# A change to a kernel

A Trainium2 kernel in raw Bass. Each change is traced through the code before it is run; then its result is given, and at the end why.

## The inputs

From the reference program:

~~~python
D_MODEL = 1024
BATCH = 1
SEQ = 512
DEPTH = 2
DEC_BATCH = 8
DEC_SEQ = 1
PAST_LEN = 1024
PAGE_SIZE = 128
HEAD_DIM = 64
A_HEADS = 4
A_KV_HEADS = 2
IDX_HEADS = 4
IDX_DIM = 64
TOPK_MAX = 256
B_HEADS = 4
C_HEADS = 4
D_HEADS = 4
D_GROUPS = 2
D_STATE = 128
D_CONV = 4
D_FF = 2816
FFN_CONV = 3
N_BRANCH = 4
ROPE_THETA = 10000.0
Q_BLOCK = 128
CHUNK = 128
EPS = 1e-6
NEG = -1e30
A_Q = A_HEADS * HEAD_DIM
A_KV = A_KV_HEADS * HEAD_DIM
A_IQ = IDX_HEADS * IDX_DIM
B_W = B_HEADS * HEAD_DIM
C_W = C_HEADS * HEAD_DIM
D_W = D_HEADS * HEAD_DIM
D_BC = D_GROUPS * D_STATE
D_CONV_CH = D_W + 2 * D_BC
IN_SPLITS = (A_Q, A_KV, A_KV, A_IQ, IDX_DIM, IDX_HEADS, B_W, B_W, B_W, C_W, C_W, C_W, C_HEADS, C_HEADS, C_W, D_W, D_CONV_CH, D_HEADS, N_BRANCH * D_MODEL)
IN_W = sum(IN_SPLITS)
kernel_name = 'hybrid_dsa_stickbreak_mlstm_ssd_convffn_step'
f32 = jnp.float32
~~~

The reference program's inputs, by name, type and shape:

~~~text
x_prompt: float32 [1, 512, 1024]
x_sample: float32 [8, 1, 1024]
cache_a_k: float32 [2, 80, 128, 2, 64]
cache_a_v: float32 [2, 80, 128, 2, 64]
cache_a_kidx: float32 [2, 80, 128, 64]
cache_b_k: float32 [2, 80, 128, 4, 64]
cache_b_v: float32 [2, 80, 128, 4, 64]
state_c_C: float32 [2, 8, 4, 64, 64]
state_c_n: float32 [2, 8, 4, 64]
state_c_m: float32 [2, 8, 4]
state_d_conv: float32 [2, 8, 3, 768]
state_d_ssm: float32 [2, 8, 4, 64, 128]
state_ffn_conv: float32 [2, 8, 2, 5632]
page_table: int32 [8, 8]
norm_mix_pre: float32 [2, 1024]
norm_mix_post: float32 [2, 1024]
w_in: float32 [2, 1024, 7760]
c_b_i: float32 [2, 4]
c_b_f: float32 [2, 4]
c_norm: float32 [2, 256]
d_conv_w: float32 [2, 4, 768]
d_conv_b: float32 [2, 768]
d_dt_bias: float32 [2, 4]
d_A_log: float32 [2, 4]
d_D: float32 [2, 4]
d_norm: float32 [2, 256]
w_br_a: float32 [2, 256, 1024]
w_br_b: float32 [2, 256, 1024]
w_br_c: float32 [2, 256, 1024]
w_br_d: float32 [2, 256, 1024]
w_out: float32 [2, 1024, 1024]
norm_ffn_pre: float32 [2, 1024]
norm_ffn_post: float32 [2, 1024]
ffn_up: float32 [2, 1024, 5632]
ffn_conv_w: float32 [2, 3, 5632]
ffn_conv_b: float32 [2, 5632]
ffn_down: float32 [2, 2816, 1024]
~~~

## The kernel

This version passes the check below. Parts that the changes do not touch are left out, as marked.

~~~python
import concourse.bass as bass
from concourse import mybir
from contextlib import ExitStack
L = 2
NPR = 512
NSM = 8
TOK = NPR + NSM
HALF = TOK // 2
DM = 1024
KD = DM // 128
DFF = 2816
JF = DFF // 128
NT = NPR // 128
PAGES = 8
PAST = 1024
POOL = 80
HD = 64
TOPK_P = 128
TOPK_S = 256
RING = 4
SLOT = 8 * 128
NEG = -1e30
TAKEN = -3e38
EPS = 1e-6
AQ, AK, AV, IQ, SM, BQ, BK, BV, CQ, CK, CV, CO, DZ, XX, XB, XC = (
    0, 2, 3, 4, 6, 7, 9, 11, 13, 15, 17, 19, 21, 23, 25, 27)
NPROJ = 29
IKD = 29
NF = 31
MERGED = 23
T_SM, T_AV, T_BV, T_CK, T_CV, T_XX, T_XB = -1, 0, 1, 3, 5, 7, 9
TO_TM = [(SM, T_SM), (AV, T_AV), (BV, T_BV), (BV + 1, T_BV + 1), (CK, T_CK), (CK + 1, T_CK + 1),
         (CV, T_CV), (CV + 1, T_CV + 1), (XX, T_XX), (XX + 1, T_XX + 1), (XB, T_XB), (XB + 1, T_XB + 1)]
V_NPRE, V_NPOST, V_FPRE, V_FPOST, V_CN, V_DN, V_DCW, V_DCB = 0, 8, 16, 24, 32, 34, 36, 60
V_FCW, V_FCB, V_D, V_BI, V_BFD, V_AL, V_SBI, V_SBF, V_SBD, V_SAL = 66, 198, 242, 244, 248, 256, 260, 262, 264, 266
NV = 268
S_N, S_M, S_DC, S_FC = 0, 16, 32, 176
NST = 880
C_ID, C_ONE, C_TRI, C_NTRI, C_NONE, C_PERM, C_DUP1, C_DUP2, C_BLK = (128 * i for i in range(9))
C_SEL = 1152
C_SELP = C_SEL + 512
C_SELS = C_SEL
C_AIW = C_SELP + 256
C_EM = C_AIW + 32
C_EB = C_EM + 8
C_SGN = C_EB + 32
C_EPS = C_SGN + 8
C_COS = C_EPS + 1
C_SIN = C_COS + TOK
NC_ = C_SIN + TOK
OFF = [0, 512, 896, 1152]
TRI_W = 1280
K_REC, V_REC = 512, 384
UPS = PAGES // 2
NU = NSM * UPS
class Signal:
    def __init__(self, sem, per):
        self.sem, self.per, self.n = sem, per, 0
    def nth(self, l, k):
        return self.sem, l * self.per + k + 1
    def all(self, l):
        return self.sem, (l + 1) * self.per
def trunk_kernel(nc, x_in, pages, consts, vecs, states, c_state, d_state, k_c, v_c,
                 w_proj, w_gate, w_br, w_out, w_up, w_down,
                 y_out, ka_o, va_o, ki_o, kb_o, vb_o, pc_o, pn_o, pm_o, dconv_o, dconv_s_o, pssm_o,
                 fconv_o, fconv_s_o, sc_o, sn_o, sm_o, sssm_o):
    f32 = mybir.dt.float32
    ALU = mybir.AluOpType
    ACT = mybir.ActivationFunctionType
    AX = mybir.AxisListType.X
    ctx = ExitStack()
    with ctx:
        def sb(name, shape, dt=f32):
            return ctx.enter_context(nc.sbuf_tensor(name, shape, dt))
        signals = []
        def sig(name, per):
            s = Signal(ctx.enter_context(nc.semaphore(name)), per)
            signals.append((name, s))
            return s
        X = sb("X", [128, KD, TOK])
        XN = sb("XN", [128, KD, TOK])
        F = sb("F", [128, NF, TOK])
        TM = sb("TM", [128, 11, NT, 128])
        R = sb("R", [128, RING, SLOT])
        S = sb("S", [128, 5, TOK])
        B1 = sb("B1", [128, TRI_W])
        B2 = sb("B2", [128, TRI_W])
        B3 = sb("B3", [128, TRI_W])
        K = sb("K", [128, NC_])
        V = sb("V", [128, L, NV])
        ST = sb("ST", [128, NST])
        CS = sb("CS", [128, 2, NSM, HD])
        HS = sb("HS", [128, 2, NSM, 128])
        PT = sb("PT", [1, NSM * PAGES], mybir.dt.int32)
        DO = sb("DO", [128, 6, 11])
        FO = sb("FO", [128, 2 * JF, 10])
        RT = sb("RT", [128, NT, 96])
        SMT = sb("SMT", [128, NT, 64])
        NEGA = sb("NEGA", [128, 8])
        SROW = sb("SROW", [128, 512])
        MR = sb("MR", [4, 512])
        ML = sb("ML", [4, 1])
        U4 = sb("U4", [128, NT])
        VU = sb("VU", [128, NT, HD])
        PST = sb("PST", [128, 386])
        M8 = sb("M8", [128, 8])
        MX = sb("MX", [128, 16])
        QI = sb("QI", [64, NSM, 32])
        QA = sb("QA", [128, NSM, 32])
        QB = sb("QB", [128, 2, NSM, 32])
        IWW = sb("IWW", [32, 8])
        DG = sb("DG", [32, 32])
        STM = S[0:8, 2:4, 0:512].rearrange("p a (c d) -> p a c d", d=128)
        SS = sb("SS", [128, 24, 16])
        OS = sb("OS", [128, 32])
        PS = ctx.enter_context(nc.psum_tensor("PS", [128, 8, 512], f32))
        def kc(col, n=128, p0=0, p1=128):
            return K[p0:p1, col:col + n]
        def pair(b):
            return PS[:, b:b + 2, 0:HALF]
        def halves(ap):
            return ap.rearrange("p (a t) -> p a t", a=2)
        ident = kc(C_ID)
        eps = K[:, C_EPS:C_EPS + 1]
        one = K[:, C_ONE:C_ONE + 1]
        loaded = sig("inputs_loaded", 0)
        pt_loaded = sig("page_table_loaded", 0)
        st_loaded = sig("states_loaded", 3 * 16)
        slot_full = [sig(f"slot{i}_full", 0) for i in range(RING)]
        tile_used = sig("tile_used", NPROJ + 2 * NU + 40 + 8 + 44 + 22)
        sq_ready = sig("squares_ready", 32)
        sq_added = sig("squares_added", 32)
        sum_ready = sig("sum_of_squares_ready", 4)
        root_ready = sig("root_ready", 4)
        norm_out = sig("norm_applied", 32)
        proj_out = sig("projection_copied", NPROJ)
        scaled = sig("queries_keys_scaled", 2)
        perm_done = sig("rotated_halves_ready", 7)
# ... lines 139 to 238 left out
        gl_done = sig("gelu_done", JF)
        h_ready = sig("hidden_ready", JF)
        dn_done = sig("down_chunk_done", 8)
        stored = sig("outputs_stored", 0)
        N_STORES = {0: 0}
        act_own = sig("act_own", 0)
        dve_own = sig("dve_own", 0)
        pool_own = sig("pool_own", 0)
        tiles_per = tile_used.per
        FIRST = {"proj": 0, "K": NPROJ, "V": NPROJ + NU, "gate": NPROJ + 2 * NU, "out": NPROJ + 2 * NU + 40,
                 "up": NPROJ + 2 * NU + 48, "down": NPROJ + 2 * NU + 92}
        full_at, at = [], [0] * RING
        for l in range(L):
            for n in range(tiles_per):
                cache = FIRST["K"] <= n < FIRST["gate"]
                at[(l * tiles_per + n) % RING] += 32 if cache else 16
                full_at.append(at[(l * tiles_per + n) % RING])
        def slot(l, n):
            return R[:, (l * tiles_per + n) % RING, :]
        def tile_done(l, n):
            return tile_used.nth(l, n)
        def full(l, n):
            m = l * tiles_per + n
            return slot_full[m % RING].sem, full_at[m]
        block = ctx.enter_context(nc.Block())
        @block.sync
        def _(sp):
            sp.dma_start(PT[:, :], pages).then_inc(pt_loaded.sem, 16)
            for dst, src in ((X[:, :, :], x_in), (K[:, :], consts), (V[:, :, :], vecs)):
                sp.dma_start(dst, src).then_inc(loaded.sem, 16)
            sp.wait_ge(pt_loaded.sem, 16)
            def room(l, n):
                m = l * tiles_per + n
                if m >= RING:
                    sp.wait_ge(tile_used.sem, m - RING + 1)
            def tile(l, n, src, width):
                room(l, n)
                sp.dma_start(slot(l, n)[:, 0:width], src).then_inc(full(l, n)[0], 16)
            for l in range(L):
                if l:
                    sp.wait_ge(stored.sem, N_STORES_UPTO[l - 1])
                sp.dma_start(ST[:, :], states[l]).then_inc(st_loaded.sem, 16)
                sp.dma_start(CS[:, :, :, :], c_state[l]).then_inc(st_loaded.sem, 16)
                sp.dma_start(HS[:, :, :, :], d_state[l]).then_inc(st_loaded.sem, 16)
                for c in range(NPROJ):
                    tile(l, c, w_proj[l, c], 1024)
                for what, rec, src in (("K", K_REC, k_c), ("V", V_REC, v_c)):
                    for u in range(NU):
                        n = FIRST[what] + u
                        room(l, n)
                        for j in range(2):
                            pg = sp.value_load(PT[0:1, 2 * u + j:2 * u + j + 1], min_val=0, max_val=POOL - 1)
                            sp.dma_start(slot(l, n)[:, rec * j:rec * (j + 1)],
                                         src[l, bass.ds(pg, 1)].rearrange("o p c -> (o p) c"))\
                              .then_inc(full(l, n)[0], 16)
                for d in range(KD):
                    for br in range(4):
                        tile(l, FIRST["gate"] + 5 * d + br, w_gate[l, 4 * d + br], 1024)
                    tile(l, FIRST["gate"] + 5 * d + 4, w_br[l, d], 1024)
                for d in range(KD):
                    tile(l, FIRST["out"] + d, w_out[l, d], 1024)
                for j in range(2 * JF):
                    tile(l, FIRST["up"] + j, w_up[l, j], 1024)
                for j in range(JF):
                    tile(l, FIRST["down"] + j, w_down[l, j], SLOT)
            sp.wait_ge(norm_out.sem, L * norm_out.per)
            sp.dma_start(y_out, X[:, :, :]).then_inc(stored.sem, 16)
            sp.wait_ge(stored.sem, N_STORES_UPTO[L])
        @block.tensor
        def _(pe):
            pe.wait_ge(loaded.sem, 48)
            mm = nc.tensor.matmul
            def dense(l, n, bank, rhs, blocks, first, last):
                pe.wait_ge(*full(l, n))
                w = slot(l, n)
                for k, r in enumerate(blocks):
                    for a in range(2):
                        i = mm(PS[:, bank + a, 0:HALF], w[:, k * 128:(k + 1) * 128],
                               rhs(r)[:, a * HALF:(a + 1) * HALF],
                               start=first and k == 0, stop=last and k == len(blocks) - 1)
                return i
            def used(l, n):
                pass
            def norm_sum(l, j):
                pe.wait_ge(*sq_added.nth(l, 8 * j + 7))
                for a in range(2):
                    i = mm(PS[:, 4 + a, 0:HALF], kc(C_ONE), S[:, 2, a * HALF:(a + 1) * HALF], start=True, stop=True)
                i.then_inc(sum_ready.sem, 1)
            def finish(i, s):
                i.then_inc(s.sem, 1)
            for l in range(L):
                norm_sum(l, 0)
                for c in range(NPROJ):
                    pe.wait_ge(*norm_out.nth(l, 7))
                    if c >= 2:
                        pe.wait_ge(*proj_out.nth(l, c - 2))
                    dense(l, c, 2 * (c % 2), lambda r: XN[:, r, :], range(KD), True, True).then_inc(tile_used.sem, 1)
                for i, c in enumerate([AQ, AQ + 1, AK, IQ, IQ + 1, SM, SM]):
                    pe.wait_ge(*proj_out.nth(l, c))
                    if i >= 2:
                        pe.wait_ge(*perm_used.nth(l, i - 2))
                    if i < 2:
                        pe.wait_ge(*root_ready.nth(l, 0))
                    for a in range(2):
                        if i < 5:
                            ins = mm(PS[:, 4 + 2 * (i % 2) + a, 0:HALF], kc(C_PERM),
                                     F[:, c, a * HALF:(a + 1) * HALF], start=True, stop=True)
                        else:
                            ins = mm(PS[:, 4 + 2 * (i % 2) + a, 0:HALF], kc((C_DUP1, C_DUP2)[i - 5], 128, 0, 64),
                                     F[0:64, c, a * HALF:(a + 1) * HALF], start=True, stop=True)
                    finish(ins, perm_done)
                pe.wait_ge(*rope_done.nth(l, 5))
# ... lines 351 to 362 left out
                CIN = SMT[:, :, 16:24]
# ... lines 364 to 478 left out
                    def logits(i, start):
                        return mm(PS[:, 4 + i, 0:NPR - 128 * i], F[r0:r0 + 64, BK + c, 128 * i:128 * i + 128],
                                  F[r0:r0 + 64, BQ + c, 128 * i:NPR], start=start, stop=True)
# ... lines 482 to 530 left out
                for u in range(NU):
                    b, t = divmod(u, UPS)
                    n = FIRST["K"] + u
                    pe.wait_ge(*full(l, n))
                    rec = slot(l, n).rearrange("p (j k c) -> p k j c", j=2, k=4)
                    bank, col = t // 2, 256 * (t % 2)
# ... lines 537 to 547 left out
                    for c in range(2):
                        ins = mm(PS[0:32, 2 + bank, col:col + 256], QB[:, c, b, :], rec[:, 1 + c],
                                 start=st and c == 0, stop=end and c == 1, skip_group_check=True)
                    ins.then_inc(tile_used.sem, 1)
                finish(mm(PS[0:32, 7, 0:8], K[64:68, C_AIW:C_AIW + 32], F[64:68, SM, NPR:TOK],
                          start=True, stop=True), sx_done)
# ... lines 554 to 580 left out
                for u in range(NU):
                    b, t = divmod(u, UPS)
                    n = FIRST["V"] + u
                    pe.wait_ge(*full(l, n))
                    for jj in range(2):
                        j, v0 = 2 * t + jj, V_REC * jj
                        mm(PS[:, 6, 4 * b:4 * b + 4], slot(l, n)[:, v0:v0 + 128],
                           S[:, 2, 32 * j + 4 * b:32 * j + 4 * b + 4], start=j == 0, stop=j == 7)
                        for c in range(2):
                            ins = mm(PS[:, 2 + c, 2 * b:2 * b + 2],
                                     slot(l, n)[:, v0 + 128 + 128 * c:v0 + 256 + 128 * c],
                                     S[:, 3, 32 * j + 4 * b + 2 * c:32 * j + 4 * b + 2 * c + 2],
                                     start=j == 0, stop=j == 7)
                    ins.then_inc(tile_used.sem, 1)
                pe.wait_ge(*sa_out.nth(l, 0))
                for s in (c_out, d_out):
                    pe.wait_ge(*s.nth(l, 1))
                for d in range(KD):
                    nb = FIRST["gate"] + 5 * d + 4
                    for br, o in enumerate((AQ, BQ, CQ, DZ)):
                        q = 4 * d + br
                        if q >= 2:
                            pe.wait_ge(*g_sig.nth(l, q - 2))
                        dense(l, nb - 4 + br, 2 * (q % 2), lambda r: XN[:, r, :], range(KD), True, True)\
                            .then_inc(tile_used.sem, 1)
                    pe.wait_ge(*full(l, nb))
                    for br, o in enumerate((AQ, BQ, CQ, DZ)):
                        q = 4 * d + br
                        if q >= 2:
                            pe.wait_ge(*br_used.nth(l, q - 2))
                        for k in range(2):
                            for a in range(2):
                                ins = mm(PS[:, 4 + 2 * (q % 2) + a, 0:HALF],
                                         slot(l, nb)[:, 256 * br + 128 * k:256 * br + 128 * k + 128],
                                         F[:, o + k, a * HALF:(a + 1) * HALF], start=k == 0, stop=k == 1)
                        finish(ins, tile_used if br == 3 else br_done)
                pe.wait_ge(*br_used.nth(l, 31))
                for d in range(KD):
                    if d >= 2:
                        pe.wait_ge(*sq_ready.nth(l, 8 + d - 2))
                    else:
                        pe.wait_ge(*g_sig.nth(l, 30 + d))
                    dense(l, FIRST["out"] + d, 2 * (d % 2), lambda r: F[:, MERGED + r, :], range(KD), True, True)\
                        .then_inc(tile_used.sem, 1)
                norm_sum(l, 1)
                norm_sum(l, 2)
                pe.wait_ge(*norm_out.nth(l, 23))
                for j in range(2 * JF):
                    if j >= 4:
                        pe.wait_ge(*up_evac.nth(l, j - 4))
                    dense(l, FIRST["up"] + j, 2 * (j % 4), lambda r: XN[:, r, :], range(KD), True, True)\
                        .then_inc(tile_used.sem, 1)
                for d in range(KD):
                    if d >= 2:
                        pe.wait_ge(*sq_ready.nth(l, 24 + d - 2))
                    else:
                        pe.wait_ge(*up_evac.nth(l, 2 * JF - 1))
                        pe.wait_ge(*h_ready.nth(l, JF - 1))
                    for k in range(JF):
                        t, e = divmod(JF * d + k, 8)
                        n = FIRST["down"] + t
                        if e == 0 or k == 0:
                            pe.wait_ge(*full(l, n))
                        for a in range(2):
                            ins = mm(PS[:, 2 * (d % 2) + a, 0:HALF], slot(l, n)[:, 128 * e:128 * e + 128],
                                     F[:, k, a * HALF:(a + 1) * HALF], start=k == 0, stop=k == JF - 1)
                        if k == JF - 1:
                            ins.then_inc(dn_done.sem, 1)
                            if e == 7:
                                pe.wait_ge(*dn_done.nth(l, d))
                                pe.sem_inc(tile_used.sem, 1)
                        elif e == 7:
                            ins.then_inc(tile_used.sem, 1)
                norm_sum(l, 3)
        @block.scalar
        def _(act):
            A = nc.scalar.activation
            def do(ins, s=act_own):
                ins.then_inc(s.sem, 1)
                s.n += 1
                act.wait_ge(s.sem, s.n)
            stores = [0]
            def store(dst, src):
                act.dma_start(dst, src).then_inc(stored.sem, 16)
            act.wait_ge(loaded.sem, 48)
            def squares(l, j, src):
                for k in range(KD):
                    m = 8 * j + k
                    if k >= 2:
                        act.wait_ge(*sq_added.nth(l, m - 2))
                    do(A(S[:, k % 2, :], src(k), ACT.Square), sq_ready)
            def root(l, j):
                act.wait_ge(*sum_ready.nth(l, j))
                do(A(halves(S[:, 3, :]), pair(4), ACT.Sqrt, bias=eps, scale=1.0 / DM), root_ready)
            for l in range(L):
                squares(l, 0, lambda k: X[:, k, :]) if l == 0 else None
                if l:
                    for k in range(KD):
                        act.wait_ge(*norm_out.nth(l - 1, 31))
                        if k >= 2:
                            act.wait_ge(*sq_added.nth(l, k - 2))
                        do(A(S[:, k % 2, :], X[:, k, :], ACT.Square), sq_ready)
                root(l, 0)
                for c in range(NPROJ):
                    act.wait_ge(*tile_done(l, c))
                    do(A(halves(F[:, c, :]), pair(2 * (c % 2)), ACT.Copy), proj_out)
                if l:
                    act.wait_ge(stored.sem, N_STORES_UPTO[l - 1])
                for c in range(7):
                    if c < 6:
                        if c >= 2:
                            pass
                        else:
                            act.wait_ge(*rope_done.nth(l, 5))
# ... lines 695 to 697 left out
                    if c >= 1:
                        act.wait_ge(*cv_done.nth(l, c - 1))
                        do(A(DO[:, c - 1, :], F[:, XX + c - 1, NPR - 3:TOK], ACT.Copy), cv_saved)
                        do(A(F[:, XX + c - 1, :], S[:, (c - 1) % 2, :], ACT.Silu), xbc_ready)
                for i, (src, dst) in enumerate(TO_TM):
# ... lines 703 to 806 left out
                def wide(ap):
                    return ap.rearrange("p (a c) -> p a c", a=2)
                act.wait_ge(*sx_done.nth(l, 0))
                do(A(wide(B3[0:32, 0:1024]), PS[0:32, 4:6, :], ACT.Relu))
                do(A(B3[0:32, 1024:1025], PS[0:32, 6, 0:1], ACT.Relu), sx_relu)
                do(A(wide(B1[0:32, 0:1024]), PS[0:32, 2:4, :], ACT.Copy), sb_zc)
                act.wait_ge(*sx_done.nth(l, 1))
                do(A(wide(B2[0:8, 0:1024]), PS[0:8, 4:6, :], ACT.Copy))
                do(A(B2[0:8, 1024:1025], PS[0:8, 7, 0:1], ACT.Copy), sx_score)
                act.wait_ge(*sb_zt.nth(l, 0))
                do(A(S[:, 1, 0:256], PS[:, 2, 0:256], ACT.Copy))
                do(A(S[:, 0, 0:256], S[:, 1, 0:256], ACT.Abs))
                do(A(S[:, 0, 0:256], S[:, 0, 0:256], ACT.Exp, scale=-1.0))
# ... lines 820 to 822 left out
                act.wait_ge(*sx_bc.nth(l, 0))
                act.wait_ge(*sa_max.nth(l, 0))
                do(A(B1[0:32, 0:1025], B1[0:32, 0:1025], ACT.Exp, bias=MX[0:32, 8:9], scale=0.125,
                     accum_out=MX[0:32, 9:10]), sa_exp)
                act.wait_ge(*sa_tr.nth(l, 0))
                do(A(S[:, 2, 0:256], PS[:, 4, 0:256], ACT.Copy), sa_trc)
                for q in range(32):
                    act.wait_ge(*tile_done(l, FIRST["gate"] + 5 * (q // 4) + q % 4))
                    if q >= 4:
                        act.wait_ge(*br_used.nth(l, q - 4))
                    do(A(halves(S[:, q % 4, :]), pair(2 * (q % 2)), ACT.Sigmoid), g_sig)
                def evac(l, j, done):
                    for d in range(KD):
                        act.wait_ge(*done(d))
                        do(A(halves(XN[:, d, :]), pair(2 * (d % 2)), ACT.Copy))
                        if d >= 2:
                            act.wait_ge(*sq_added.nth(l, 8 * j + d - 2))
                        else:
                            act.wait_ge(*(br_used.nth(l, 31) if j == 1 else h_ready.nth(l, JF - 1)))
                        do(A(halves(S[:, d % 2, :]), pair(2 * (d % 2)), ACT.Square), sq_ready)
                    root(l, j)
                evac(l, 1, lambda d: tile_done(l, FIRST["out"] + d))
                for k in range(KD):
                    act.wait_ge(*norm_out.nth(l, 8 + k))
                    if k >= 2:
                        act.wait_ge(*sq_added.nth(l, 16 + k - 2))
                    do(A(S[:, k % 2, :], X[:, k, :], ACT.Square), sq_ready)
                root(l, 2)
                for j in range(JF):
                    for g in range(2):
                        m = 2 * j + g
                        ch = g * JF + j
                        act.wait_ge(*tile_done(l, FIRST["up"] + m))
                        if m >= 2:
                            act.wait_ge(*fcv.nth(l, m - 2))
                        else:
                            act.wait_ge(*norm_out.nth(l, 23))
                        do(A(halves(S[:, g, :]), pair(2 * (m % 4)), ACT.Copy))
                        do(A(FO[:, ch, :], S[:, g, NPR - 2:TOK], ACT.Copy))
                        if j:
                            act.wait_ge(*h_ready.nth(l, j - 1))
                        do(A(halves(S[:, 2 + g, :]), pair(2 * (m % 4)), ACT.Identity,
                             bias=V[:, l, V_FCB + ch:V_FCB + ch + 1],
                             scale=V[:, l, V_FCW + 3 * ch + 2:V_FCW + 3 * ch + 3]), up_evac)
                    act.wait_ge(*fcv.nth(l, 2 * j + 1))
                    do(A(S[:, 4, :], S[:, 3, :], ACT.Gelu_apprx_tanh), gl_done)
                store(fconv_o[l], FO[:, :, :])
                store(fconv_s_o[l], ST[:, S_FC:S_FC + 4 * JF * 8])
                evac(l, 3, lambda d: dn_done.nth(l, d))
        @block.vector
        def _(dve):
            v_ = nc.vector
            def do(ins, s=dve_own):
                ins.then_inc(s.sem, 1)
                s.n += 1
                dve.wait_ge(s.sem, s.n)
            def tt(out, a, b, op, s=dve_own):
                do(v_.tensor_tensor(out, a, b, op), s)
            def stt(out, a, sc, b, o0, o1, s=dve_own):
                do(v_.scalar_tensor_tensor(out, a, sc, b, o0, o1), s)
            def ts(out, a, s1, s2, o0, o1, s=dve_own):
                do(v_.tensor_scalar(out, a, s1, s2, o0, o1), s)
# ... lines 885 to 887 left out
            def add_squares(l, j):
                for k in range(KD):
                    dve.wait_ge(*sq_ready.nth(l, 8 * j + k))
                    if k == 0:
                        do(v_.tensor_copy(S[:, 2, :], S[:, 0, :]), sq_added)
                    else:
                        tt(S[:, 2, :], S[:, 2, :], S[:, k % 2, :], ALU.add, sq_added)
                dve.wait_ge(*root_ready.nth(l, j))
                do(v_.reciprocal(S[:, 3, :], S[:, 3, :]))
            def pre_norm(l, j, col):
                add_squares(l, j)
                for k in range(KD):
                    stt(XN[:, k, :], X[:, k, :], V[:, l, col + k:col + k + 1], S[:, 3, :], ALU.mult, ALU.mult,
                        norm_out)
            def post_norm(l, j, col):
                add_squares(l, j)
                for k in range(KD):
                    stt(S[:, 4, :], XN[:, k, :], V[:, l, col + k:col + k + 1], S[:, 3, :], ALU.mult, ALU.mult)
                    tt(X[:, k, :], X[:, k, :], S[:, 4, :], ALU.add, norm_out)
            for l in range(L):
                def vc(col, n=1, p0=0, p1=128):
                    return V[p0:p1, l, col:col + n]
                pre_norm(l, 0, V_NPRE)
                for i, c in enumerate([AQ, AQ + 1, AK, IQ, IQ + 1]):
                    dve.wait_ge(*proj_out.nth(l, c))
                    tt(S[:, 0, :], F[:, c, :], kc(C_COS, TOK), ALU.mult)
                    dve.wait_ge(*perm_done.nth(l, i))
                    tt(halves(S[:, 1, :]), pair(4 + 2 * (i % 2)), halves(kc(C_SIN, TOK)), ALU.mult, perm_used)
                    tt(F[:, c, :], S[:, 0, :], S[:, 1, :], ALU.add, rope_done)
                dve.wait_ge(*perm_done.nth(l, 5))
                tt(halves(S[:, 0, :]), pair(6), halves(kc(C_COS, TOK)), ALU.mult, perm_used)
                dve.wait_ge(*perm_done.nth(l, 6))
                tt(halves(S[:, 1, :]), pair(4), halves(kc(C_SIN, TOK)), ALU.mult, perm_used)
                tt(F[:, IKD, :], S[:, 0, :], S[:, 1, :], ALU.add, rope_done)
                dve.wait_ge(st_loaded.sem, 48 * (l + 1))
                for c in range(6):
                    dve.wait_ge(*cv_init.nth(l, c))
                    y, x = S[:, c % 2, :], F[:, XX + c, :]
                    for k in range(3):
                        w = vc(V_DCW + 4 * c + k)
                        d = 3 - k
                        stt(y[:, d:NPR], x[:, 0:NPR - d], w, y[:, d:NPR], ALU.mult, ALU.add)
                        o = S_DC + 24 * c + 8 * k
                        stt(y[:, NPR:TOK], ST[:, o:o + 8], w, y[:, NPR:TOK], ALU.mult, ALU.add,
                            cv_done if k == 2 else dve_own)
                dve.wait_ge(*scaled.nth(l, 1))
                def place(t, h):
                    return t.rearrange("p b c -> p (b c)")[:, h:h + 36 * 7 + 1:36]
# ... lines 936 to 944 left out
                def bc3(ap, n, axis_len):
                    return ap.unsqueeze(1).to_broadcast([128, n, axis_len])
# ... lines 947 to 968 left out
                def fs(c0):
                    return F[:, c0:c0 + 2, NPR:TOK]
                def ss(i):
                    return SS[:, i, :].rearrange("p (c b) -> p c b", c=2)
                def bb(col):
                    return vc(col, 2).unsqueeze(2).to_broadcast([128, 2, NSM])
                dve.wait_ge(*xbc_ready.nth(l, 5))
# ... lines 976 to 1016 left out
                    def over(i):
                        return SS[:, i, 8 * c:8 * c + 8].unsqueeze(2).to_broadcast([128, NSM, wide])
# ... lines 1019 to 1125 left out
                def wide(ap):
                    return ap.rearrange("p (a c) -> p a c", a=2)
# ... lines 1128 to 1130 left out
                tt(wide(B1[0:32, 0:1024]), PS[0:32, 0:2, :], wide(B3[0:32, 0:1024]), ALU.add)
                tt(B1[0:32, 1024:1025], PS[0:32, 6, 1:2], B3[0:32, 1024:1025], ALU.add)
                do(v_.reduce_max(MX[0:32, 8:9], B1[0:32, 0:1025], AX))
                ts(MX[0:32, 8:9], MX[0:32, 8:9], -0.125, None, ALU.mult, ALU.bypass, sa_max)
# ... lines 1135 to 1139 left out
                tt(OS[:, :].rearrange("p (b h) -> p b h", h=4), PS[:, 7, 0:32].rearrange("p (b h) -> p b h", h=4),
                   F[:, AV, NPR:TOK].unsqueeze(2).to_broadcast([128, NSM, 4]), ALU.mult)
                dve.wait_ge(*tile_done(l, FIRST["V"] + NU - 1))
                tt(OS[:, :], OS[:, :], PS[:, 6, 0:32], ALU.add)
                for h in range(4):
                    r0 = 64 * (h // 2)
                    do(v_.tensor_copy(F[r0:r0 + 64, AQ + h % 2, NPR:TOK], OS[r0:r0 + 64, h:32:4]))
                for h in range(4):
                    r0, c = 64 * (h % 2), h // 2
                    do(v_.tensor_copy(F[r0:r0 + 64, BQ + c, NPR:TOK], PS[r0:r0 + 64, 2 + c, h % 2:16:2]),
                       sa_out if h == 3 else dve_own)
                dve.wait_ge(stored.sem, N_STORES_MID[l])
                for d in range(KD):
                    for br in range(4):
                        q = 4 * d + br
                        dve.wait_ge(*g_sig.nth(l, q))
                        dve.wait_ge(*(tile_done(l, FIRST["gate"] + 5 * d + 4) if br == 3
                                      else br_done.nth(l, 3 * d + br)))
                        p = pair(4 + 2 * (q % 2))
                        if br == 0:
                            tt(halves(F[:, MERGED + d, :]), halves(S[:, q % 4, :]), p, ALU.mult, br_used)
                        else:
                            tt(halves(S[:, 4, :]), halves(S[:, q % 4, :]), p, ALU.mult)
                            tt(F[:, MERGED + d, :], F[:, MERGED + d, :], S[:, 4, :], ALU.add, br_used)
                post_norm(l, 1, V_NPOST)
                pre_norm(l, 2, V_FPRE)
                for j in range(JF):
                    for g in range(2):
                        m, ch = 2 * j + g, g * JF + j
                        dve.wait_ge(*up_evac.nth(l, m))
                        u, y = S[:, g, :], S[:, 2 + g, :]
                        for k in range(2):
                            w = vc(V_FCW + 3 * ch + k)
                            d = 2 - k
                            stt(y[:, d:NPR], u[:, 0:NPR - d], w, y[:, d:NPR], ALU.mult, ALU.add)
                            o = S_FC + 16 * ch + 8 * k
                            stt(y[:, NPR:TOK], ST[:, o:o + 8], w, y[:, NPR:TOK], ALU.mult, ALU.add,
                                fcv if k == 1 else dve_own)
                    dve.wait_ge(*gl_done.nth(l, j))
                    tt(F[:, j, :], S[:, 2, :], S[:, 4, :], ALU.mult, h_ready)
                post_norm(l, 3, V_FPOST)
        @block.gpsimd
        def _(pool):
            g_ = nc.gpsimd
            def do(ins, s=pool_own):
                ins.then_inc(s.sem, 1)
                s.n += 1
                pool.wait_ge(s.sem, s.n)
            def diagonal(buf, i, base):
                return g_.affine_select(out=buf[:, OFF[i]:OFF[i] + 128], in_=buf[:, OFF[i]:OFF[i] + 128],
                                        pattern=[[1, 128]], compare_op=ALU.is_ge, fill=0.0, base=base,
                                        channel_multiplier=-1)
            pool.wait_ge(loaded.sem, 48)
            for l in range(L):
                pool.wait_ge(*proj_out.nth(l, CK + 1))
                do(g_.tensor_scalar(F[:, BQ:BQ + 2, :], F[:, BQ:BQ + 2, :], 0.125, None, ALU.mult), scaled)
                do(g_.tensor_scalar(F[:, CK:CK + 2, :], F[:, CK:CK + 2, :], 0.125, None, ALU.mult), scaled)
                pool.wait_ge(*r_trc.nth(l, 0))
                for s in range(8):
                    if s >= 2:
                        pool.wait_ge(*r_bc.nth(l, s - 2))
                    md = (B1, B2)[s % 2]
                    id8 = K[0:8, C_ID:C_ID + 8]
                    if s < 4:
                        out = md[0:8, 0:1024].rearrange("p (h b d) -> p h b d", h=2, b=NSM)
                        for hh in range(2):
                            do(g_.tensor_tensor(out[:, hh], STM[:, s // 4, s % 4, 64 * hh:64 * hh + 64].unsqueeze(1)
                                                .to_broadcast([8, NSM, HD]),
                                                id8.unsqueeze(2).to_broadcast([8, NSM, HD]), ALU.mult),
                               r_md if hh else pool_own)
                    else:
                        out = md[0:8, 0:1024].rearrange("p (b d) -> p b d", b=NSM)
                        do(g_.tensor_tensor(out, STM[:, s // 4, s % 4, :].unsqueeze(1).to_broadcast([8, NSM, 128]),
                                            id8.unsqueeze(2).to_broadcast([8, NSM, 128]), ALU.mult), r_md)
                for v in range(8):
                    pool.wait_ge(*ex_done.nth(l, v))
                    for i in range(NT):
                        do(diagonal(B1, i, 0), ex_mask if i == NT - 1 else pool_own)
                for h in range(4):
                    pool.wait_ge(*sp_done.nth(l, h))
                    for i in range(NT):
                        do(diagonal(B2, i, -1), sp_mask if i == NT - 1 else pool_own)
                    pool.wait_ge(*a_exp.nth(l, h))
                    for i in range(NT):
                        do(diagonal(B3, i, -1), a_mask if i == NT - 1 else pool_own)
                for i in range(NT):
                    pool.wait_ge(*ix_sum.nth(l, i))
                    blk = B1[:, 128 * i:128 * i + 128]
                    do(g_.affine_select(out=blk, in_=blk, pattern=[[-1, 128]], compare_op=ALU.is_ge, fill=NEG,
                                        base=0, channel_multiplier=1), ix_mask)
N_MID, N_END, N_ALL = 15, 17, 17
N_STORES_MID = [16 * (N_ALL * l + N_MID) for l in range(L)]
N_STORES_UPTO = [16 * N_ALL * (l + 1) for l in range(L)] + [16 * (N_ALL * L + 1)]
def _f(a, *order):
    return a
def kernel(**inputs):
# ... lines 1236 to 1256 left out
    def tiles(m, kk, nn):
        return m.reshape(L, kk, 128, nn, 128).transpose(0, 3, 2, 1, 4).reshape(L, nn, 128, kk * 128)
# ... lines 1259 to 1265 left out
    up = tiles(g["ffn_up"], KD, 2 * JF).reshape(L, 2, JF, 128, 1024).transpose(0, 2, 1, 3, 4)
# ... lines 1267 to 1269 left out
    def fm(v, n):
        return v.reshape(L, n, 128).transpose(0, 2, 1)
    def bcast(v):
        return np.broadcast_to(v[:, None, :], (L, 128, v.shape[1]))
    def heads(v):
        return np.repeat(v.reshape(L, 2, 2), 64, 2).transpose(0, 2, 1)
# ... lines 1276 to 1331 left out
    def dram(name):
        arr[name] = np.ascontiguousarray(arr[name])
        return nc.dram_tensor(name, arr[name].shape, dt_of(arr[name].dtype), kind="ExternalInput").ap()
# ... lines 1335 to 1339 left out
    outs = {n: nc.dram_tensor(n, s, mybir.dt.float32, kind="ExternalOutput").ap() for n, s in shapes.items()}
# ... lines 1341 to 1346 left out
    def rows(t, c):
        return t.reshape(L, -1, c, TOK).transpose(0, 3, 2, 1).reshape(L, TOK, -1)
# ... lines 1349 to 1376 left out
~~~

## The check

Each version is built for the chip and then run in the instruction-level simulator with its race detector on. The run must end, and the outputs must be finite and agree with the reference within bounds. A version can fail by a data race, a semaphore race, a deadlock, NaN or inf, wrong values, a read of memory that it has not written, or a refusal by the build. The simulator fills memory that was never written with NaN and refuses most reads of bytes that still belong to an earlier tile. The race detector takes semaphore waits and drains, with what follows from them, as order. Queue order serves between TensorE's matmuls and transposes, except in the row-tile case below; on another engine it does not order a compute instruction's write after an earlier compute instruction's read, whatever the distance. It also counts as data races, when nothing orders them, two engines on one PSUM bank and 32-partition quadrant, reads included; two matmuls from different row tiles of one tiling mode into one bank and quadrant; and two Pool instructions in which different Q7 cores both read or both write the same 16 partitions, the cores being counted from each operand's start partition. A wait on an engine's compute instruction covers its earlier compute instructions. Most reads of SBUF or PSUM bytes last written under another tensor's name are refused, padding included.

## Change 1, to the kernel above

~~~diff
--- before.py
+++ after.py
@@ -65,6 +65,7 @@
                  y_out, ka_o, va_o, ki_o, kb_o, vb_o, pc_o, pn_o, pm_o, dconv_o, dconv_s_o, pssm_o,
                  fconv_o, fconv_s_o, sc_o, sn_o, sm_o, sssm_o):
     f32 = mybir.dt.float32
+    f32r = mybir.dt.float32r
     ALU = mybir.AluOpType
     ACT = mybir.ActivationFunctionType
     AX = mybir.AxisListType.X
@@ -78,14 +79,20 @@
             signals.append((name, s))
             return s
         X = sb("X", [128, KD, TOK])
-        XN = sb("XN", [128, KD, TOK])
+        XH = sb("XH", [128, KD, TOK], f32r)
+        RB = sb("RB", [128, TOK])
         F = sb("F", [128, NF, TOK])
-        TM = sb("TM", [128, 11, NT, 128])
+        with nc.sbuf_tensor("TM", [128, 11, NT, 128], f32) as TM:
+            pass
+        WH = sb("WH", [128, 2, SLOT], f32r)
+        WL = sb("WL", [128, 2, SLOT], f32r)
+        sb("TM_rest", [128, 11 * NT * 128 - 4 * SLOT])
         R = sb("R", [128, RING, SLOT])
         S = sb("S", [128, 5, TOK])
-        B1 = sb("B1", [128, TRI_W])
-        B2 = sb("B2", [128, TRI_W])
-        B3 = sb("B3", [128, TRI_W])
+        with nc.sbuf_tensor("B1", [128, TRI_W], f32) as B1, nc.sbuf_tensor("B2", [128, TRI_W], f32) as B2, \
+                nc.sbuf_tensor("B3", [128, TRI_W], f32) as B3, nc.sbuf_tensor("VU", [128, NT, HD], f32) as VU:
+            pass
+        XL = sb("XL", [128, KD, TOK], f32r)
         K = sb("K", [128, NC_])
         V = sb("V", [128, L, NV])
         ST = sb("ST", [128, NST])
@@ -101,7 +108,6 @@
         MR = sb("MR", [4, 512])
         ML = sb("ML", [4, 1])
         U4 = sb("U4", [128, NT])
-        VU = sb("VU", [128, NT, HD])
         PST = sb("PST", [128, 386])
         M8 = sb("M8", [128, 8])
         MX = sb("MX", [128, 16])
@@ -128,6 +134,11 @@
         st_loaded = sig("states_loaded", 3 * 16)
         slot_full = [sig(f"slot{i}_full", 0) for i in range(RING)]
         tile_used = sig("tile_used", NPROJ + 2 * NU + 40 + 8 + 44 + 22)
+        xt_ready = sig("normalised_ready", 16)
+        xh_ready = sig("leading_part_ready", 16)
+        xl_again = sig("rest_part_ready_again", 8)
+        w_hi = sig("weight_leading_part_ready", 105)
+        w_lo = sig("weight_rest_part_ready", 105)
         sq_ready = sig("squares_ready", 32)
         sq_added = sig("squares_added", 32)
         sum_ready = sig("sum_of_squares_ready", 4)
@@ -257,6 +268,11 @@
             return R[:, (l * tiles_per + n) % RING, :]
         def tile_done(l, n):
             return tile_used.nth(l, n)
+        def split_no(n):
+            return (n if n < FIRST["K"] else n - FIRST["up"] + 61 if n >= FIRST["up"]
+                    else NPROJ + (n - FIRST["gate"]) // 5 * 4 + (n - FIRST["gate"]) % 5)
+        SPLIT = (list(range(NPROJ)) + [FIRST["gate"] + 5 * (q // 4) + q % 4 for q in range(32)]
+                 + [FIRST["up"] + j for j in range(2 * JF)])
         def full(l, n):
             m = l * tiles_per + n
             return slot_full[m % RING].sem, full_at[m]
@@ -317,8 +333,17 @@
                                rhs(r)[:, a * HALF:(a + 1) * HALF],
                                start=first and k == 0, stop=last and k == len(blocks) - 1)
                 return i
-            def used(l, n):
-                pass
+            def dense_split(l, n, bank):
+                m = split_no(n)
+                pe.wait_ge(*w_hi.nth(l, m))
+                pe.wait_ge(*w_lo.nth(l, m))
+                for k in range(KD):
+                    for w, x in ((WH, XH), (WH, XL), (WL, XH)):
+                        for a in range(2):
+                            i = mm(PS[:, bank + a, 0:HALF], w[:, m % 2, k * 128:(k + 1) * 128],
+                                   x[:, k, a * HALF:(a + 1) * HALF], start=k == 0 and w is WH and x is XH,
+                                   stop=k == KD - 1 and w is WL)
+                i.then_inc(tile_used.sem, 1)
             def norm_sum(l, j):
                 pe.wait_ge(*sq_added.nth(l, 8 * j + 7))
                 for a in range(2):
@@ -332,7 +357,7 @@
                     pe.wait_ge(*norm_out.nth(l, 7))
                     if c >= 2:
                         pe.wait_ge(*proj_out.nth(l, c - 2))
-                    dense(l, c, 2 * (c % 2), lambda r: XN[:, r, :], range(KD), True, True).then_inc(tile_used.sem, 1)
+                    dense_split(l, c, 2 * (c % 2))
                 for i, c in enumerate([AQ, AQ + 1, AK, IQ, IQ + 1, SM, SM]):
                     pe.wait_ge(*proj_out.nth(l, c))
                     if i >= 2:
@@ -595,14 +620,14 @@
                 pe.wait_ge(*sa_out.nth(l, 0))
                 for s in (c_out, d_out):
                     pe.wait_ge(*s.nth(l, 1))
+                pe.wait_ge(*xl_again.nth(l, 7))
                 for d in range(KD):
                     nb = FIRST["gate"] + 5 * d + 4
                     for br, o in enumerate((AQ, BQ, CQ, DZ)):
                         q = 4 * d + br
                         if q >= 2:
                             pe.wait_ge(*g_sig.nth(l, q - 2))
-                        dense(l, nb - 4 + br, 2 * (q % 2), lambda r: XN[:, r, :], range(KD), True, True)\
-                            .then_inc(tile_used.sem, 1)
+                        dense_split(l, nb - 4 + br, 2 * (q % 2))
                     pe.wait_ge(*full(l, nb))
                     for br, o in enumerate((AQ, BQ, CQ, DZ)):
                         q = 4 * d + br
@@ -628,8 +653,7 @@
                 for j in range(2 * JF):
                     if j >= 4:
                         pe.wait_ge(*up_evac.nth(l, j - 4))
-                    dense(l, FIRST["up"] + j, 2 * (j % 4), lambda r: XN[:, r, :], range(KD), True, True)\
-                        .then_inc(tile_used.sem, 1)
+                    dense_split(l, FIRST["up"] + j, 2 * (j % 4))
                 for d in range(KD):
                     if d >= 2:
                         pe.wait_ge(*sq_ready.nth(l, 24 + d - 2))
@@ -669,6 +693,18 @@
                     if k >= 2:
                         act.wait_ge(*sq_added.nth(l, m - 2))
                     do(A(S[:, k % 2, :], src(k), ACT.Square), sq_ready)
+            def split(l, m):
+                if m < 105:
+                    act.wait_ge(*full(l, SPLIT[m]))
+                    if m >= 2:
+                        act.wait_ge(*tile_done(l, SPLIT[m - 2]))
+                    elif l:
+                        act.wait_ge(*tile_done(l - 1, SPLIT[103 + m]))
+                    do(A(WH[:, m % 2, :], slot(l, SPLIT[m]), ACT.Copy), w_hi)
+            def leading(l, half):
+                for k in range(KD):
+                    act.wait_ge(*xt_ready.nth(l, 8 * half + k))
+                    do(A(XH[:, k, :], S[:, k % 2, :], ACT.Copy), xh_ready)
             def root(l, j):
                 act.wait_ge(*sum_ready.nth(l, j))
                 do(A(halves(S[:, 3, :]), pair(4), ACT.Sqrt, bias=eps, scale=1.0 / DM), root_ready)
@@ -680,8 +716,12 @@
                         if k >= 2:
                             act.wait_ge(*sq_added.nth(l, k - 2))
                         do(A(S[:, k % 2, :], X[:, k, :], ACT.Square), sq_ready)
+                split(l, 0)
                 root(l, 0)
+                leading(l, 0)
                 for c in range(NPROJ):
+                    if c + 1 < NPROJ:
+                        split(l, c + 1)
                     act.wait_ge(*tile_done(l, c))
                     do(A(halves(F[:, c, :]), pair(2 * (c % 2)), ACT.Copy), proj_out)
                 if l:
@@ -826,32 +866,39 @@
                      accum_out=MX[0:32, 9:10]), sa_exp)
                 act.wait_ge(*sa_tr.nth(l, 0))
                 do(A(S[:, 2, 0:256], PS[:, 4, 0:256], ACT.Copy), sa_trc)
+                split(l, NPROJ)
                 for q in range(32):
+                    if q + 1 < 32:
+                        split(l, NPROJ + q + 1)
                     act.wait_ge(*tile_done(l, FIRST["gate"] + 5 * (q // 4) + q % 4))
                     if q >= 4:
                         act.wait_ge(*br_used.nth(l, q - 4))
                     do(A(halves(S[:, q % 4, :]), pair(2 * (q % 2)), ACT.Sigmoid), g_sig)
-                def evac(l, j, done):
+                def evac(l, j, done, out):
                     for d in range(KD):
                         act.wait_ge(*done(d))
-                        do(A(halves(XN[:, d, :]), pair(2 * (d % 2)), ACT.Copy))
+                        do(A(halves(F[:, out + d, :]), pair(2 * (d % 2)), ACT.Copy))
                         if d >= 2:
                             act.wait_ge(*sq_added.nth(l, 8 * j + d - 2))
                         else:
                             act.wait_ge(*(br_used.nth(l, 31) if j == 1 else h_ready.nth(l, JF - 1)))
                         do(A(halves(S[:, d % 2, :]), pair(2 * (d % 2)), ACT.Square), sq_ready)
                     root(l, j)
-                evac(l, 1, lambda d: tile_done(l, FIRST["out"] + d))
+                evac(l, 1, lambda d: tile_done(l, FIRST["out"] + d), 0)
                 for k in range(KD):
                     act.wait_ge(*norm_out.nth(l, 8 + k))
                     if k >= 2:
                         act.wait_ge(*sq_added.nth(l, 16 + k - 2))
                     do(A(S[:, k % 2, :], X[:, k, :], ACT.Square), sq_ready)
+                split(l, 61)
                 root(l, 2)
+                leading(l, 1)
                 for j in range(JF):
                     for g in range(2):
                         m = 2 * j + g
                         ch = g * JF + j
+                        if m + 1 < 2 * JF:
+                            split(l, 61 + m + 1)
                         act.wait_ge(*tile_done(l, FIRST["up"] + m))
                         if m >= 2:
                             act.wait_ge(*fcv.nth(l, m - 2))
@@ -868,7 +915,7 @@
                     do(A(S[:, 4, :], S[:, 3, :], ACT.Gelu_apprx_tanh), gl_done)
                 store(fconv_o[l], FO[:, :, :])
                 store(fconv_s_o[l], ST[:, S_FC:S_FC + 4 * JF * 8])
-                evac(l, 3, lambda d: dn_done.nth(l, d))
+                evac(l, 3, lambda d: dn_done.nth(l, d), JF)
         @block.vector
         def _(dve):
             v_ = nc.vector
@@ -894,20 +941,34 @@
                         tt(S[:, 2, :], S[:, 2, :], S[:, k % 2, :], ALU.add, sq_added)
                 dve.wait_ge(*root_ready.nth(l, j))
                 do(v_.reciprocal(S[:, 3, :], S[:, 3, :]))
+            def split(l, m):
+                if m < 105:
+                    dve.wait_ge(*w_hi.nth(l, m))
+                    tt(WL[:, m % 2, :], slot(l, SPLIT[m]), WH[:, m % 2, :].bitcast(f32), ALU.subtract, w_lo)
             def pre_norm(l, j, col):
                 add_squares(l, j)
+                do(v_.tensor_copy(RB[:, :], S[:, 3, :]))
+                def rest(k):
+                    dve.wait_ge(*xh_ready.nth(l, 4 * j + k))
+                    tt(XL[:, k, :], S[:, k % 2, :], XH[:, k, :].bitcast(f32), ALU.subtract, norm_out)
                 for k in range(KD):
-                    stt(XN[:, k, :], X[:, k, :], V[:, l, col + k:col + k + 1], S[:, 3, :], ALU.mult, ALU.mult,
-                        norm_out)
-            def post_norm(l, j, col):
+                    if k >= 2:
+                        rest(k - 2)
+                    stt(S[:, k % 2, :], X[:, k, :], V[:, l, col + k:col + k + 1], RB[:, :], ALU.mult, ALU.mult,
+                        xt_ready)
+                rest(6)
+                rest(7)
+            def post_norm(l, j, col, out):
                 add_squares(l, j)
                 for k in range(KD):
-                    stt(S[:, 4, :], XN[:, k, :], V[:, l, col + k:col + k + 1], S[:, 3, :], ALU.mult, ALU.mult)
+                    stt(S[:, 4, :], F[:, out + k, :], V[:, l, col + k:col + k + 1], S[:, 3, :], ALU.mult, ALU.mult)
                     tt(X[:, k, :], X[:, k, :], S[:, 4, :], ALU.add, norm_out)
             for l in range(L):
                 def vc(col, n=1, p0=0, p1=128):
                     return V[p0:p1, l, col:col + n]
                 pre_norm(l, 0, V_NPRE)
+                for m in range(NPROJ):
+                    split(l, m)
                 for i, c in enumerate([AQ, AQ + 1, AK, IQ, IQ + 1]):
                     dve.wait_ge(*proj_out.nth(l, c))
                     tt(S[:, 0, :], F[:, c, :], kc(C_COS, TOK), ALU.mult)
@@ -1148,10 +1209,16 @@
                     r0, c = 64 * (h % 2), h // 2
                     do(v_.tensor_copy(F[r0:r0 + 64, BQ + c, NPR:TOK], PS[r0:r0 + 64, 2 + c, h % 2:16:2]),
                        sa_out if h == 3 else dve_own)
+                for k in range(KD):
+                    stt(S[:, k % 2, :], X[:, k, :], V[:, l, V_NPRE + k:V_NPRE + k + 1], RB[:, :], ALU.mult, ALU.mult)
+                    tt(XL[:, k, :], S[:, k % 2, :], XH[:, k, :].bitcast(f32), ALU.subtract, xl_again)
                 dve.wait_ge(stored.sem, N_STORES_MID[l])
+                split(l, NPROJ)
                 for d in range(KD):
                     for br in range(4):
                         q = 4 * d + br
+                        if q + 1 < 32:
+                            split(l, NPROJ + q + 1)
                         dve.wait_ge(*g_sig.nth(l, q))
                         dve.wait_ge(*(tile_done(l, FIRST["gate"] + 5 * d + 4) if br == 3
                                       else br_done.nth(l, 3 * d + br)))
@@ -1161,11 +1228,14 @@
                         else:
                             tt(halves(S[:, 4, :]), halves(S[:, q % 4, :]), p, ALU.mult)
                             tt(F[:, MERGED + d, :], F[:, MERGED + d, :], S[:, 4, :], ALU.add, br_used)
-                post_norm(l, 1, V_NPOST)
+                post_norm(l, 1, V_NPOST, 0)
                 pre_norm(l, 2, V_FPRE)
+                split(l, 61)
                 for j in range(JF):
                     for g in range(2):
                         m, ch = 2 * j + g, g * JF + j
+                        if m + 1 < 2 * JF:
+                            split(l, 61 + m + 1)
                         dve.wait_ge(*up_evac.nth(l, m))
                         u, y = S[:, g, :], S[:, 2 + g, :]
                         for k in range(2):
@@ -1177,7 +1247,7 @@
                                 fcv if k == 1 else dve_own)
                     dve.wait_ge(*gl_done.nth(l, j))
                     tt(F[:, j, :], S[:, 2, :], S[:, 4, :], ALU.mult, h_ready)
-                post_norm(l, 3, V_FPOST)
+                post_norm(l, 3, V_FPOST, JF)
         @block.gpsimd
         def _(pool):
             g_ = nc.gpsimd
~~~

### Trace

1. The diff in order.
   - Adds `f32r`. `XN` becomes `XH` (f32r, same size). Adds `RB`.
   - `TM` is allocated and released, then `WH`, `WL`, `TM_rest` take its bytes. `B1`, `B2`, `B3`, `VU` are released and `XL` takes theirs.
   - New semaphores `xt_ready` 16, `xh_ready` 16, `xl_again` 8, `w_hi` 105, `w_lo` 105 per layer. New `split_no` and `SPLIT`.
   - TensorE: `dense_split` replaces `dense` for the projections, gates and up tiles. One wait on `xl_again` comes before the gates.
   - ScalarE: `split` (slot to `WH`), `leading` (S rows 0/1 to `XH`). `evac` writes `F[:, out + d]`, with out 0 or 22.
   - VectorE: `split` (`WL`), a new `pre_norm` with `RB` and `rest`, `post_norm` from `F`, `XL` rebuilt before the gates, and splits in the proj, gate and up phases.

2. Space. Old tensors per partition: X 16640, XN 16640, F 64480, TM 22528, R 16384, S 10400, B1–B3 15360, K 12164, V 2144, ST 3520, CS 4096, HS 8192, which is 192548. PT through OS add 17572 (PT 256, DO 264, FO 1760, RT 1536, SMT 1024, NEGA 32, SROW 2048, MR 2048, ML 4, U4 16, VU 1024, PST 1544, M8 32, MX 64, QI/QA 2048, QB 2048, IWW 32, DG 128, SS 1536, OS 128), giving 210120. RB adds 2080. XL at 16640 replaces 15360 + 1024 = 16384, so +256. WH + WL + rest = 8192 + 8192 + 6144 = 22528, as before. Total 212456. The Trainium skill's SBUF page gives about 208 KiB usable, 212992. Rounding tensors up to 32 bytes (K, DO, ML, U4, PST) adds 120. It fits.

3. Indices. `split_no`: proj 0..28; gate tile 5d+br gives 29 + 4d + br, last 60; up gives 61..104. `SPLIT` has 29 + 32 + 44 = 105 entries, matching. `SPLIT[103 + m]` for m = 0, 1 names the preceding layer's last two. `evac` with out = 22 reaches F[29], below NF = 31.

4. Does `pre_norm` order its scratch? k = 0, 1 write S rows 0 and 1. At k = 2, `rest(0)` waits `xh_ready` 1, so ScalarE has read row 0, and VectorE's own subtraction has completed before row 0 is rewritten. Last: `rest(6)`, `rest(7)`. `norm_out` still gets eight, and j = 2 maps to 8 + k in both new semaphores. That closes.

5. Are recycled slots and halves guarded? ScalarE's `split(m)` waits `full` and `tile_done(SPLIT[m - 2])`. TensorE waited both `w_hi` and `w_lo` of m-2 before that tile, so `WH[m % 2]` and the ring slot have been read by VectorE too. VectorE follows `w_hi` m. The ring's `room` rests on `tile_used`, which now also follows both readers. Closed.

6. Do the aliased bytes change hands in order? WH/WL are wholly rewritten under their own names before each read. TM's writers come after the projections' `tile_done`. At m = 29 ScalarE has passed `sa_tr`, behind earlier TensorE work. XL over B1–B3 and VU is rewritten after `tile_done` of the last V tile, with `xl_again` waited by TensorE. Some attention lines are left out, so TM's and the B buffers' middle users cannot all be listed. In the printed lines nothing is open.

7. F[0..7] in `evac(l, 1, ...)`: K and V outputs may still be being stored from F. VectorE's `dve.wait_ge(stored.sem, N_STORES_MID[l])` precedes `br_used`, TensorE's out tiles wait `br_used` 31, and ScalarE waits those tiles. Ordered. F[22..29] in the last `evac` is outside the 22 hidden chunks that TensorE reads, and ScalarE waits `norm_out` 31 before reusing it in the next layer.

8. Projection phase, by hand. ScalarE: split 0, root, leading, then at c: split c+1, wait tile c, copy c. TensorE at c waits `w_hi` c, `w_lo` c and `proj_out` c-2. VectorE runs splits 0..28 with no wait but `w_hi`. At c = 2, ScalarE has made split 2 in trip c = 1 after tile 0; VectorE follows freely. At c = 28 no further split is made. No cycle here.

9. Gate phase: does VectorE's in-order stream supply `w_lo` early enough for TensorE? Take l = 0, d = 0. TensorE's first inner loop runs all four gate tiles before any branch product:
   `dense_split(l, nb - 4 + br, 2 * (q % 2))` for q = 0, 1, 2, 3. These wait `w_lo` for m = 29, 30, 31, 32. Only afterwards does the second loop reach `finish(ins, tile_used if br == 3 else br_done)`.
   VectorE: `split(l, NPROJ)` gives `w_lo` 29 (value 30). Trip q = 0 runs `split(l, NPROJ + q + 1)`, giving `w_lo` 30 (value 31). It then waits `g_sig` 0 and `br_done.nth(l, 0)`, value 1. Split 31 is in trip q = 1, behind that wait.

10. Follow the three engines. ScalarE makes split 29, then split 30; waits gate tile 0; signals `g_sig` 0; in trip 1 makes split 31 after tile 0, waits gate tile 1, signals `g_sig` 1; in trip 2 it makes split 32 after gate tile 1, then waits gate tile 2. TensorE has finished gates 0 and 1 and stands in gate 2 at `pe.wait_ge(*w_lo.nth(l, m))` with m = 31, needing value 32; the value is 31. VectorE stands on `br_done` >= 1, which TensorE increments only after gate 3 and branch product 0. TensorE waits for VectorE, VectorE for TensorE.

11. Can any other line break this cycle? `w_lo` is incremented only in VectorE's `split`, and `br_done` only in TensorE's second loop. The old version had no such edge: gates needed just the ring and `g_sig`, so VectorE could sit on `br_done` while all four ran. The ring does not help, since tile 31's slot is already full and its leading part written. No schedule differs, because each engine issues in order and a wait blocks its stream.

12. The up phase for comparison: VectorE's `split(61 + m + 1)` precedes its wait on `up_evac` m, and TensorE's tile m needs `up_evac` m-4 and splits up to m. VectorE stays one ahead, so that phase has no cycle.

13. Ranking. Placement, aliasing and scratch ordering hold as far as printed. The cycle between `w_lo` 31 and `br_done` 0 arises in the first layer's first gate group on every schedule, before any output is finished. The forecast is a hang.

Verdict before the run: it deadlocks (chance of passing: 3 in 100).

### Result

The version deadlocked.

~~~text
DeadlockException: Deadlock detected!
simulate(): machine quiescent with 44 timeline(s) still parked — deadlock:
  core 0 I-19723: parked on SemWait { wait: SyncWait { sync_type: semaphore, id: 107, ant_name: Some("tile_used"), wait_mode: sem_ge_imm, wait_value: Some(96), wait_reg: None }, receive_overhead_ns: 8 }
  core 0 I-1983: parked on SemWait { wait: SyncWait { sync_type: semaphore, id: 107, ant_name: Some("tile_used"), wait_mode: sem_ge_imm, wait_value: Some(96), wait_reg: None }, receive_overhead_ns: 0 }
  core 0 I-24068: parked on SemWait { wait: SyncWait { sync_type: semaphore, id: 217, ant_name: Some("branch_done"), wait_mode: sem_ge_imm, wait_value: Some(1), wait_reg: None }, receive_overhead_ns: 7 }
  core 0 I-27891: parked on SemWait { wait: SyncWait { sync_type: semaphore, id: 118, ant_name: Some("projection_copied"), wait_mode: sem_ge_imm, wait_value: Some(46), wait_reg: None }, receive_overhead_ns: 35 }
  core 0 I-7310: parked on SemWait { wait: SyncWait { sync_type: semaphore, id: 112, ant_name: Some("weight_rest_part_ready"), wait_mode: sem_ge_imm, wait_value: Some(32), wait_reg: None }, receive_overhead_ns: 29 }
[cut]
~~~

## Trying a fix

Steps 9 and 10 found this: the park on `weight_rest_part_ready` 32 is TensorE at split 31, that on `branch_done` 1 is VectorE. A repair must finish each group's four `WL` splits before VectorE waits for that group's branch product; the printed loop head suffices.

~~~diff
--- before.py
+++ after.py
@@ -1214,10 +1214,9 @@
                     tt(XL[:, k, :], S[:, k % 2, :], XH[:, k, :].bitcast(f32), ALU.subtract, xl_again)
                 dve.wait_ge(stored.sem, N_STORES_MID[l])
-                split(l, NPROJ)
                 for d in range(KD):
                     for br in range(4):
+                        split(l, NPROJ + 4 * d + br)
+                    for br in range(4):
                         q = 4 * d + br
-                        if q + 1 < 32:
-                            split(l, NPROJ + q + 1)
                         dve.wait_ge(*g_sig.nth(l, q))
                         dve.wait_ge(*(tile_done(l, FIRST["gate"] + 5 * d + 4) if br == 3
~~~

VectorE now needs only `w_hi` for four splits, and ScalarE supplies each after tile m-2 and, from the second group on, `br_used` values already given. `WL` halves stay guarded through `w_hi`. The count stays 32 and the last index 60. No cycle remains in the printed lines. The risk is what the hang hid: aliased bytes of `TM` and `B1` against left-out stores, and the values in layer 1. Chance of passing: 82 in 100.

The patched version passed the check.

The run confirms that the build, both layers and the values pass in the simulator; the patched version was not run on a chip. The patch cures the fault and keeps the whole splitting. The "must" above holds only while TensorE runs a group's four gates before its first branch product; a TensorE loop that interleaved gates and products would need fewer splits before that wait (not run). It gives up one overlap: the next group's first `WL` split now follows this group's last product add. That one split could also go before the waits of trip `br == 3`, an arrangement that no run here tested.

## Why change 1 failed

The rule: a blocked wait holds every later instruction of its engine, so whatever another engine needs from that engine in order to satisfy that wait must be issued before it. It comes from the code's order and the message. Before the change the gate matmuls took no per-tile operand from VectorE. The Trainium skill's page on debugging hangs lists unsatisfiable semaphore waits as a hang cause, so a chip would hang too (not run).

The trace in hindsight. The forecast of a hang was right, and steps 9 and 10 decided it. The counts were recomputed: 105 entries in `SPLIT`, 212456 bytes plus 120 of rounding, and gate tiles from 93. Step 6 rested partly on left-out attention lines. The patched version leaves the splitting's buffers and the projection and up phases as they were, so its pass settles those doubts for the simulator. The trace named no second fault, and the run showed none.

To carry over. When an added per-tile producer sits in one engine's loop, check how many tiles the consumer takes before it raises the signal that this loop waits on; the producer must issue all of those before that wait.
